# A change to a kernel

A Trainium2 kernel in raw Bass. Each change is traced through the code before it is run; then its result is given, and at the end why.

## The inputs

From the reference program:

~~~python
D_MODEL = 1024
BATCH = 1
SEQ = 512
DEPTH = 1
GRID_W = 64
CTX_LEN = 256
DA_HEADS = 4
DA_HEAD_DIM = 64
DA_V_DIM = 2 * DA_HEAD_DIM
DA_WIDTH = DA_HEADS * DA_V_DIM
HG_HEADS = 4
HG_HEAD_DIM = 128
HG_WIDTH = HG_HEADS * HG_HEAD_DIM
MIX_WIDTH = DA_WIDTH + HG_WIDTH
IN_WIDTH = 3 * DA_WIDTH + 5 * HG_WIDTH
SPLITS = (DA_WIDTH, 2 * DA_WIDTH, 3 * DA_WIDTH, 3 * DA_WIDTH + HG_WIDTH,
          3 * DA_WIDTH + 2 * HG_WIDTH, 3 * DA_WIDTH + 3 * HG_WIDTH, 3 * DA_WIDTH + 4 * HG_WIDTH)
CTX_KV_END = 3 * DA_WIDTH + 3 * HG_WIDTH
CTX_SPLITS = (DA_WIDTH, 2 * DA_WIDTH, 2 * DA_WIDTH + HG_WIDTH, 2 * DA_WIDTH + 2 * HG_WIDTH)
CHUNK = 64
Q_BLOCK = 128
N_EXPERTS = 16
CAPACITY_FACTOR = 2
EXPERT_FF = 1024
ROPE_THETA = 10000.0
NORM_EPS = 1e-6
N_MIXERS = 3
N_LAYERS_A = len(range(0, DEPTH, N_MIXERS))
N_LAYERS_B = len(range(1, DEPTH, N_MIXERS))
N_LAYERS_C = len(range(2, DEPTH, N_MIXERS))
RMS_EPS = 1e-6
D_FF = 4 * D_MODEL
CONV_W = 4
GDN_DK = 128
GDN_DV = 128
def setup_inputs(seed=0):
    out = dict(first_inputs(seed))
    for name, value in second_inputs(seed + 1).items():
        if name != "x":
            out[name + "_2"] = value
    return out
def setup_inputs(seed=0):
    import zlib
    import numpy as np
    out = dict(_drawn_inputs(seed))
    spreads = {}
    factors = {'norm_post_ffn': 3.047,
     'norm_mix_g_2': 3.326,
     'norm_mlp_g_2': 11.962,
     'gdn_o_norm_g_2': 18.12,
     'final_norm_g_2': 7.689}
    for name, (base, spread) in spreads.items():
        noise = np.random.default_rng([zlib.crc32(name.encode()), seed]).standard_normal(out[name].shape)
        drawn = base * np.exp(spread * noise) if base else spread * noise
        out[name] = jnp.asarray(drawn.astype(out[name].dtype))
    for name, factor in factors.items():
        out[name] = (out[name] * factor).astype(out[name].dtype)
    return out
~~~

## The kernel

This version passes the check below. Parts that the changes do not touch are left out, as marked.

~~~python
import math
import numpy as np
import concourse.bass as bass
import concourse.mybir as mybir
F32 = mybir.dt.float32
F32R = mybir.dt.float32r
U8 = mybir.dt.uint8
ALU = mybir.AluOpType
ACT = mybir.ActivationFunctionType
AX = mybir.AxisListType
P = 128
D = 1024
KD = D // P
T = 512
TC = 256
TT = T // P
CT = TC // P
TA = T + TC
AT = TA // P
COLS = 512
GRID_W = 64
HEADS = 4
# ... lines 23 to 26 left out
CAP = 2 * T // EXPERTS
# ... lines 28 to 31 left out
LEVELS = [1, 2, 4, 8, 16, 32, 64]
KB = 1024
V_C, V_CCTX, V_PREMIX, V_PREFFN, V_MIX2, V_MLP2, V_BADA, V_LB = 0, 8, 16, 24, 32, 40, 48, 96
V_ROWS = 112
# ... lines 36 to 40 left out
def shape_constants():
# ... lines 42 to 50 left out
    after = (i[:, None] > i[None, :]).astype(np.float32)
# ... lines 52 to 61 left out
    for L in LEVELS:
        b = i // L
# ... lines 64 to 76 left out
def allocate(nc):
    base = (nc.sbuf_base + 31) // 32 * 32
    def place(name, shape, at, dtype=F32):
        return nc.alloc_sbuf_tensor_at(name, shape, dtype, offset=base + at)
# ... lines 81 to 86 left out
    m.after = m.table[:, 3 * P:4 * P]
# ... lines 88 to 92 left out
    m.masks = place("masks", [P, 2 * len(LEVELS), P], at, U8)
    at += 2 * len(LEVELS) * P
    m.near_masks = place("near_masks", [P, len(LEVELS) - 1, P // 2], at, U8)
    at += (len(LEVELS) - 1) * P // 2
# ... lines 97 to 115 left out
    def arena(name, shape, kb, dtype=F32):
        size = int(np.prod(shape[1:])) * (1 if dtype == U8 else 4)
        assert kb * KB + size <= 122 * KB + 0, name
        return place(name, shape, work + int(kb * KB), dtype)
    def scratch(name, shape, kb, dtype=F32):
        return place(name, shape, kb * KB, dtype)
    def small(name, shape, at, dtype=F32):
        return place(name, shape, gates + at, dtype)
# ... lines 124 to 161 left out
def stream(eng, m, I, first, last, freed=None):
# ... lines 163 to 171 left out
def split_buffers(m, tag, places):
    return [[m.arena(f"{tag}_{n}{b}", [P, KD * P], kb + off, F32R) for n, off in (("hi", 0), ("lo", 4))]
            for b, kb in enumerate(places)]
def shaped(part, by_rows):
    return part[:, :].rearrange("p (k n) -> p k n", n=COLS if by_rows else P)
def product3(pe, out, a, b, start, stop):
    for i, (x, y) in enumerate(((a[0], b[0]), (a[0], b[1]), (a[1], b[0]))):
# ... lines 179 to 187 left out
def modulation(nc, m, I):
    rows = m.arena("vec_rows", [V_ROWS, P], 72)
# ... lines 190 to 217 left out
    with nc.Block() as block:
        @block.sync
        def _(sp):
            spans = [("c", V_C), ("norm_pre_mix", V_PREMIX), ("norm_pre_ffn", V_PREFFN),
                     ("norm_mix_g_2", V_MIX2), ("norm_mlp_g_2", V_MLP2), ("b_ada", V_BADA)]
            for name, at in spans:
                src = I[name].rearrange("o (k p) -> (o k) p", p=P)
                sp.dma_start(rows[at:at + src.shape[0], :], src).then_inc(rows_in, 16)
            sp.dma_start(rows[V_CCTX:V_CCTX + KD, :], I["c_ctx"].rearrange("(k p) -> k p", p=P)).then_inc(rows_in, 16)
            sp.dma_start(rows[V_LB:V_ROWS, :], I["hg_lower_bound"].rearrange("l d (h p) -> (l d h) p", p=P)).then_inc(rows_in, 16)
            sp.dma_start(conv_rows[:, :], I["gdn_conv_w_2"][0].rearrange("j (k p) -> (j k) p", p=P)).then_inc(rows_in, 16)
            sp.dma_start(m.table[:, :], I["k_table"]).then_inc(table_in, 16)
            sp.dma_start(x[:, 0:CT, :], I["ctx"][0].rearrange("(t p) d -> p t d", p=P)).then_inc(x_in[0], 16)
            sp.dma_start(x[:, CT:AT, :], I["x"][0].rearrange("(t p) d -> p t d", p=P)).then_inc(x_in[1], 16)
# ... lines 232 to 242 left out
        def _(pe):
            def turn(k):
# ... lines 245 to 248 left out
                for t in range(AT):
                    if k == 0:
                        pe.wait_ge(xn_ready, t + 1)
                    o = bank[:, b + 1, t * P:(t + 1) * P] if t < CT else bank[:, b, (t - CT) * P:(t - CT + 1) * P]
# ... lines 253 to 256 left out
            pe.transpose(bank[:, 0, 0:V_ROWS], rows[:, :], m.ident[0:V_ROWS, 0:V_ROWS])
# ... lines 258 to 275 left out
        def _(act):
            act.wait_ge(vecs_ready, 1)
            act.activation(sig[:, :], m.vecs[:, V_C:V_C + 16], ACT.Sigmoid).then_inc(sig_ready, 1)
            for t in range(AT):
                act.wait_ge(x_in[0 if t < CT else 1], 16)
# ... lines 281 to 286 left out
            for k in range(KD):
                act.wait_ge(turned, k + 1)
                act.activation(m.hT[:, k, 0:TC], bank[:, 5 + 2 * (k % 2), 0:TC], ACT.Copy).then_inc(ctx_out, 1)
        @block.vector
        def _(dve):
# ... lines 292 to 304 left out
            for k in range(KD):
                dve.wait_ge(turned, k + 1)
                dve.tensor_copy(m.hT[:, k, TC:TA], bank[:, 4 + 2 * (k % 2), :]).then_inc(lat_out, 1)
# ... lines 308 to 311 left out
            bias = m.vecs[:, V_BADA:V_BADA + 16].rearrange("p (g j) -> p g j", j=4).unsqueeze(3).to_broadcast([P, 4, 4, 2])
            link(dve.tensor_tensor(m.mod[:, 0:16, :].rearrange("p (g j) s -> p g j s", j=4), cols, bias, ALU.add))
            g = m.vecs[:, V_PREMIX:V_PREMIX + KD].unsqueeze(2).to_broadcast([P, KD, 2])
            dve.scalar_tensor_tensor(out=m.a1[:, :, :], in0=m.mod[:, 8:16, :], scalar=1.0, in1=g,
                                     op0=ALU.add, op1=ALU.mult)
def project_in(nc, m, I):
    bank = m.bank
    h = (m.arena("hT_hi", [P, KD, TA], 98, F32R), m.scratch("hT_lo", [P, KD, TA], 32, F32R))
# ... lines 320 to 325 left out
    for s, (name, major, ctx) in enumerate((("v", 0, 1), ("qT", 1, 0), ("kT", 1, 1), ("zf", 1, 1), ("zb", 1, 1),
                                            ("hv", 0, 1), ("hqT", 1, 0), ("hg", 0, 0))):
        dst = m.proj[name]
        off = 0 if ctx else TC
# ... lines 330 to 332 left out
        for i in range(4):
            if major:
                made = [len(units) + n for n in range(2 if ctx else 1)]
                units.append((TC, T, dst[:, i, TC - off:TC - off + T]))
                if ctx:
                    units.append((0, TC, dst[:, i, 0:TC]))
# ... lines 339 to 347 left out
    lat, ctx = slice(TC, TA), slice(0, TC)
# ... lines 349 to 360 left out
    full = 2 * len(LEVELS) * P
    wide_masks = m.arena("wide_masks", [P, full + (len(LEVELS) - 1) * P // 2], 32)
# ... lines 363 to 388 left out
    with nc.Block() as block:
        @block.sync
        def _(sp):
            for n, name in enumerate(("q1", "k1", "q2", "k2")):
# ... lines 393 to 396 left out
        def _(pe):
# ... lines 398 to 403 left out
            for q, (s, i, by_rows, made) in enumerate(quarters):
# ... lines 405 to 431 left out
        def _(pool):
# ... lines 433 to 435 left out
            for r, u in enumerate(turns):
# ... lines 437 to 548 left out
def attention(nc, m, I):
# ... lines 550 to 554 left out
    e = m.arena("exp_scores", [P, 2, 2, TA], 92)
    a = m.arena("softmax_diff", [P, 2, TA], 104)
    aT = m.arena("softmax_diff_T", [P, 2, TA], 110)
# ... lines 558 to 571 left out
    def scores(n, i):
        b = 3 * (n % 2)
        return bank[:, b:b + 3, :].rearrange("p a n -> p (a n)")[:, i * TA:(i + 1) * TA]
    pv = bank[:, 7, 2 * P:3 * P]
    with nc.Block() as block:
# ... lines 577 to 580 left out
        def _(pe):
            def turn(w):
# ... lines 583 to 587 left out
                for i, (b, first, count) in enumerate(HALVES):
# ... lines 589 to 591 left out
            def score(n):
# ... lines 593 to 595 left out
                for i, c0 in ((0, 0), (1, 0), (0, TC), (1, TC), (0, 2 * TC), (1, 2 * TC)):
                    c1 = c0 + TC
# ... lines 598 to 624 left out
        def _(act):
# ... lines 626 to 631 left out
            for n in range(N + 2):
                if n < N:
                    exp_of(n, 0)
                    exp_of(n, 1)
                if 1 <= n <= N:
                    w = n - 1
                    for i, (b, first, count) in enumerate(HALVES):
                        act.wait_ge(turned, 2 * w + i + 1)
                        act.activation(aT[:, w % 2, first * P:(first + count) * P], bank[:, b, 0:count * P], ACT.Copy).then_inc(diffT_ready, 1)
                if n % 2 == 0 and n < N:
                    d, h = divmod(n // 2, HEADS)
                    act.activation(m.kl[d][:, h, :], z[d][:, h, :], ACT.Identity, bias=m.ones[:, 0:1], scale=-1.0)
                if n >= 2:
                    w = n - 2
                    h, t = units[w]
                    act.wait_ge(pv_ready, w + 1)
                    act.activation(out[:, t, h * P:(h + 1) * P], pv, ACT.Copy, scale=ri[:, w, 0:1]).then_inc(pv_out, 1)
        @block.vector
        def _(dve):
            def bias_of(n, i):
                dve.wait_ge(scores_ready, n + 1)
                dve.tensor_reduce(mx[:, n, i:i + 1], scores(n, i), AX.X, ALU.max).then_inc(max_ready, 1)
                dve.wait_ge(max_ready, 2 * n + i + 1)
                dve.tensor_scalar(nb[:, n, i:i + 1], mx[:, n, i:i + 1], -SCALE, None, ALU.mult).then_inc(bias_ready, 1)
            def difference(n):
                dve.wait_ge(exp_ready, 2 * n + 2)
                dve.reciprocal(ri[:, n, :], rs[:, n, :]).then_inc(inv_ready, 1)
                dve.wait_ge(inv_ready, 2 * n + 1)
                dve.scalar_tensor_tensor(out=ratio[:, n, 0:1], in0=rs[:, n, 0:1], scalar=ri[:, n, 1:2], in1=m.neg_lam[:, :],
                                         op0=ALU.mult, op1=ALU.mult).then_inc(inv_ready, 1)
                dve.wait_ge(inv_ready, 2 * n + 2)
                if n >= 2:
                    dve.wait_ge(turned, 2 * (n - 1))
                dve.scalar_tensor_tensor(out=a[:, n % 2, :], in0=e[:, n % 2, 1, :], scalar=ratio[:, n, 0:1], in1=e[:, n % 2, 0, :],
                                         op0=ALU.mult, op1=ALU.add).then_inc(diff_ready, 1)
            for i in range(2):
                bias_of(0, i)
            for n in range(N):
                if n + 1 < N:
                    for i in range(2):
                        bias_of(n + 1, i)
                difference(n)
def recurrence(nc, m, I):
    bank, q, hv = m.bank, m.proj["hqT"], m.proj["hv"]
    z = (m.proj["zf"], m.proj["zb"])
    kl, qr, S = m.kl, m.qr, m.states
    nL = len(LEVELS)
    H = HEADS
    B = P // 2
    near = m.arena("h_near", [P, H * TT, B], 28)
    spare = [m.scratch("hg_total0", [P, H * TA // 2], 56), m.arena("hg_total1", [P, H * TA // 2], 112)]
    late = [m.arena(f"hg_late{d}", [P, H * TA // 8], 118 + 1.5 * d) for d in range(2)]
    m.rest_rows = m.arena("ada_rows2", [P, 2, COLS], 112)
    bias = m.small("ada_bias_rows", [P, 2, COLS], 4 * KB)
    norm = m.arena("ada_norm_rows", [P, 2, COLS], 24)
    rest_done = m.sem("rest_done")
    squares = m.arena("da_square", [P, P], 121)
    squared = m.sem("da_squared")
    bias_set, bias_in, bias_added = m.sem("ada_bias_set"), m.sem("ada_bias_in"), m.sem("ada_bias_added")
    kT = [m.arena(f"hkT{d}", [P, AT, COLS], 32 + 12 * d) for d in range(2)]
    sides = ((1, 0), (0, 1))
    orders = ([0, 1, 2, 3, 4], [1, 0, 5, 4, 3])
    turns = [(d, c) for d in range(2) for c in orders[d]]
    gains = [(d, j) for d in range(2) for j in range(len(orders[d]))]
    cross = nL - 1
    gain_bank = (0, 1, 6, 7, 4, 5, 2, 3, 0, 1)
    def total(d, l):
        if l >= 4:
            at = H * TA // 8 - H * TA // 2 ** (l - 1)
            return late[d][:, at:at + H * TA // 2 ** l]
        src = (z[d][:, :, :].rearrange("p h t -> p (h t)"), spare[d], z[d][:, :, :].rearrange("p h t -> p (h t)"), spare[d])[l]
        return src[:, 0:H * TA // LEVELS[l]]
    def halves(t, L):
        return t[:, :, :].rearrange("p h t -> p (h t)").rearrange("p (n two l) -> p n two l", two=2, l=L)
    def lat_halves(t, L):
        return t[:, :, :].rearrange("p h (n two l) -> p h n two l", two=2, l=L)
    def cut(h):
        return slice(h * P, (h + 1) * P)
    def pair(l):
        b = 2 * (l % 3)
        return bank[:, b:b + 2, :].rearrange("p a n -> p (a n)").rearrange("p (u n) -> p u n", n=B)
    diag_bank = bank[:, 6:8, :].rearrange("p a n -> p (a n)").rearrange("p (u n) -> p u n", n=B)
# ... lines 714 to 719 stand in the diff
    state = [m.sem(f"state_ready{d}") for d in range(2)]
    with nc.Block() as block:
        @block.sync
        def _(sp):
            sp.wait_ge(bias_set, 2)
            for g in range(8):
                at = (2 * D + g * COLS)
                q = 32 * (g % 4)
                sp.dma_start(bias[q:q + 1, g // 4, :], I["b_ada"][0:1, at:at + COLS]).then_inc(bias_in, 16)
            for g, name, at in ((0, "norm_post_mix", 0), (1, "norm_post_mix", COLS), (6, "norm_post_ffn", 0), (7, "norm_post_ffn", COLS)):
                q = 32 * (g % 4)
                sp.dma_start(norm[q:q + 1, g // 4, :], I[name][0:1, at:at + COLS]).then_inc(bias_in, 16)
            stream(sp, m, I, S_REST + 2, S_EXP, lambda s: (rest_done, s - S_REST + 1))
            sp.wait_ge(bias_in, 12 * 16)
        @block.gpsimd
# ... lines 735 to 740 stand in the diff
                src = total(d, l).rearrange("p (n two) -> p n two", two=2)
                if l:
# ... lines 743 to 748 stand in the diff
                rows = lat_halves(qr[d], L)[:, :, :, qh, :]
                far = total(d, l).rearrange("p (h n two) -> p h n two", h=H, two=2)[:, :, TC // (2 * L):, kh:kh + 1]
                dve.wait_ge(q_side[d], l + 1)
# ... lines 752 to 762 stand in the diff
                    dve.wait_ge(read_out, l)
                mask = m.near_masks[:, l, :].unsqueeze(1).to_broadcast([P, H * TT, B])
                dve.copy_predicated(near[:, :, :], mask, pair(l)).then_inc(read_out, 1)
            for d in range(2):
                dve.tensor_tensor(qr[d][:, :, :], q[:, :, :], z[d][:, :, TC:TA], ALU.mult).then_inc(q_side[d], 1)
            for l, L in enumerate(LEVELS):
                for d in range(2):
                    grow_total(d, l)
                for d in range(2):
                    dve.wait_ge(product[d], l + 1)
                    if d == 0 and l == 0:
                        dve.wait_ge(diag, 1)
                    if l:
                        dve.wait_ge(total_ready[d], l)
                    grow_key(d, l, L)
                    grow_query(d, l, L)
                if l < cross:
                    read(l)
            dve.wait_ge(rest_done, 8)
            dve.wait_ge(bias_in, 12 * 16)
            dve.tensor_tensor(m.rest_rows[:, :, :], bank[:, 6:8, :], bias[:, :, :], ALU.add).then_inc(bias_added, 1)
            dve.wait_ge(bias_added, 1)
            dve.tensor_tensor(m.rest_rows[:, :, :], m.rest_rows[:, :, :], norm[:, :, :], ALU.mult).then_inc(bias_added, 1)
            for n, (d, j) in enumerate(gains):
                dve.wait_ge(gain, n + 1)
                b = gain_bank[n]
                if j == 0:
                    dve.tensor_copy(S[d][:, 0], bank[:, b, :]).then_inc(state[d], 1)
                    continue
                if j == 1:
                    dve.wait_ge(total_ready[d], nL)
                dve.wait_ge(state[d], j)
                for h in range(H):
                    at = h * AT + orders[d][j]
                    ins = dve.scalar_tensor_tensor(out=S[d][:, j, cut(h)], in0=S[d][:, j - 1, cut(h)], scalar=total(d, nL)[:, at:at + 1],
                                                   in1=bank[:, b, cut(h)], op0=ALU.mult, op1=ALU.add)
                ins.then_inc(state[d], 1)
        @block.tensor
        def _(pe):
            def levels(l, L, d):
                qh, kh = sides[d]
                out = pair(l)
                for h in range(H):
                    for c in range(TT):
                        u = h * TT + c
                        if L < B:
                            for i in range(2):
                                at = c * P + i * B
                                mm = pe.matmul(out[i * B:(i + 1) * B, u, :].rearrange("p (n two l) -> p n two l", two=2, l=L)[:, :, qh, :],
                                               kl[d][:, h, TC + at:TC + at + B],
                                               qr[d][:, h, at:at + B].rearrange("p (n two l) -> p n two l", two=2, l=L)[:, :, qh, :],
                                               start=True, stop=True)
                        else:
                            t, s = c * P + qh * B, c * P + kh * B
                            mm = pe.matmul(out[kh * B:(kh + 1) * B, u, :], kl[d][:, h, TC + s:TC + s + B],
                                           qr[d][:, h, t:t + B], start=True, stop=True)
                mm.then_inc(product[d], 1)
            def diagonal():
                for h in range(H):
                    for c in range(TT):
                        for d in range(2):
                            for i in range(2):
                                at = c * P + i * B
                                mm = pe.matmul(diag_bank[i * B:(i + 1) * B, h * TT + c, :], kl[d][:, h, TC + at:TC + at + B],
                                               q[:, h, at:at + B], start=(d == 0), stop=(d == 1), skip_group_check=True)
                mm.then_inc(diag, 1)
            diagonal()
            for l, L in enumerate(LEVELS):
                for d in range(2):
                    pe.wait_ge(q_side[d], l + 1)
                    if l:
                        pe.wait_ge(k_side[d], l)
                    if l >= 3:
                        pe.wait_ge(read_out, l - 2)
                    levels(l, L, d)
                if l == 0:
                    pe.wait_ge(diag_out, 1)
                for j in ((0, 1), (2,), (3,), (4,), (5,), (6,), (7,))[l]:
# ... lines 841 to 847 stand in the diff
                    pe.wait_ge(kT_ready, g - 3)
                for h in range(H):
                    mm = pe.transpose(bank[:, b, cut(h)], kl[d][:, h, cut(c)], m.ident)
                mm.then_inc(k_turned, 1)
            for n, (d, j) in enumerate(gains):
                pe.wait_ge(kT_ready, min(n + 3, len(turns)))
                if n == 0:
                    pe.wait_ge(cross_out, 2)
                if n == 2:
                    pe.wait_ge(bias_added, 1)
                if n >= 8:
                    pe.wait_ge(state[0], n - 7)
                c = orders[d][j]
                for h in range(H):
                    mm = pe.matmul(bank[:, gain_bank[n], cut(h)], kT[d][:, c, cut(h)], hv[:, c, cut(h)], start=True, stop=True)
                mm.then_inc(gain, 1)
        @block.scalar
        def _(act):
            act.wait_ge(diag, 1)
            act.activation(near[:, :, :], diag_bank, ACT.Copy).then_inc(diag_out, 1)
            for t in range(TT):
                for h in range(HEADS):
                    n = t * HEADS + h
                    if n:
                        act.wait_ge(squared, n)
                    act.activation(squares[:, :], m.mix_da[:, t, h * P:(h + 1) * P], ACT.Square, accum_out=m.da_ss[:, t, h:h + 1]).then_inc(squared, 1)
            for d in range(2):
                qh, kh = sides[d]
                act.wait_ge(product[d], nL)
                act.activation(m.scores[kh * B:(kh + 1) * B, :, :].rearrange("p h (c n) -> p (h c) n", n=P)[:, :, qh * B:(qh + 1) * B],
                               pair(cross)[kh * B:(kh + 1) * B], ACT.Copy).then_inc(cross_out, 1)
            for g, (d, c) in enumerate(turns):
                act.wait_ge(k_turned, g + 1)
                if c == orders[d][0]:
                    act.wait_ge(total_ready[d], 4)
                    act.wait_ge(q_side[d], 4)
                act.activation(kT[d][:, c, :], bank[:, 2 + g % 4, :], ACT.Copy).then_inc(kT_ready, 1)
            act.wait_ge(read_out, cross)
            for i in range(2):
                act.activation(m.scores[i * B:(i + 1) * B, :, :].rearrange("p h (c n) -> p (h c) n", n=P)[:, :, i * B:(i + 1) * B],
                               near[i * B:(i + 1) * B], ACT.Copy)
def mix_outputs(nc, m, I):
    bank, hv, hg, da = m.bank, m.proj["hv"], m.proj["hg"], m.mix_da
    sq = m.scratch("mix_square", [P, 2, COLS], 56)
    o = m.scratch("mix_o", [P, 2, COLS], 60)
    sel = m.cos.rearrange("p (g n) -> p g n", g=4)
    sel_ready, gates_ready, gates_out, cols_ready, quarter_in = [
        m.sem(f"rest_{n}") for n in ("sel_ready", "gates", "gates_out", "cols", "quarter_in")]
    mod_ready = m.sem("rest_mod")
    sd = m.arena("mix_sd", [P, TT + 1, TT * HEADS], 120)
    ss = m.arena("mix_ss", [P, TT, HEADS], 120.5)
    rstd = m.arena("mix_rstd", [P, TT + 1, TT * HEADS], 121)
    o_ready, squared, summed, rooted, inverse, scaled = [
        m.sem(f"mix_{n}") for n in ("o_ready", "squared", "summed", "rooted", "inverse", "scaled")]
    da_rooted, da_inverse = m.sem("mix_da_rooted"), m.sem("mix_da_inverse")
    weights_in = m.sem("mix_weights_in")
    w = m.arena("mix_norm_w", [P, 2], 119.5)
    def heads(v):
        return v.rearrange("p (h v) -> p h v", v=P)
    def wide(v):
        return v.unsqueeze(2).to_broadcast([P, HEADS, P])
    with nc.Block() as block:
        @block.sync
        def _(sp):
            sp.dma_start(w[:, 0:1], I["da_subln"].rearrange("o p -> p o")).then_inc(weights_in, 16)
            sp.dma_start(w[:, 1:2], I["hg_norm"].rearrange("o p -> p o")).then_inc(weights_in, 16)
            sp.dma_start(m.vecs[:, V_PREFFN:V_PREFFN + KD].rearrange("p (r j) -> p r j", r=2),
                         I["norm_pre_ffn"][0, :].rearrange("(r p j) -> p r j", r=2, j=4)).then_inc(quarter_in, 16)
            sp.wait_ge(weights_in, 32)
        @block.tensor
        def _(pe):
            for c in range(TT):
                lat = slice(c * P, (c + 1) * P)
                for h in range(HEADS):
                    cut = slice(h * P, (h + 1) * P)
                    pe.matmul(bank[:, c, cut], m.scores[:, h, lat], hv[:, CT + c, cut], start=True, stop=False)
                    pe.matmul(bank[:, c, cut], m.qr[0][:, h, lat], m.states[0][:, 1 + c, cut], start=False, stop=False)
                    mm = pe.matmul(bank[:, c, cut], m.qr[1][:, h, lat], m.states[1][:, 1 + TT - 1 - c, cut], start=False, stop=True)
                mm.then_inc(o_ready, 1)
            pe.wait_ge(sel_ready, 1)
# ... lines 928 to 953 left out
        def _(dve):
            dve.tensor_copy(sel, m.ident.rearrange("p (g n) -> p g n", g=4)[:, :, 0:1].to_broadcast([P, 4, P])).then_inc(sel_ready, 1)
# ... lines 956 to 959 left out
            dve.tensor_tensor(both, both, rstd[:, TT, :].unsqueeze(2).to_broadcast([P, TT * HEADS, P]), ALU.mult)
            for c in range(TT + 1):
# ... lines 962 to 964 left out
                if c:
# ... lines 966 to 972 left out
                    if n == 0:
                        dve.wait_ge(weights_in, 32)
                        dve.tensor_scalar(m.mix_w[:, 0:HEADS], w[:, 0:1].to_broadcast([P, HEADS]), 1.0 - LAMBDA_INIT, None, ALU.mult)
                        dve.tensor_copy(m.mix_w[:, HEADS:2 * HEADS], w[:, 1:2].to_broadcast([P, HEADS]))
# ... lines 977 to 985 left out
def turn_features(nc, m, tag, sources, dst, scale=None, shift=None, loads=None):
# ... lines 987 to 989 left out
    with nc.Block() as block:
# ... lines 991 to 995 left out
        def _(pe):
            for k, tiles in enumerate(sources):
                for t, src in enumerate(tiles):
# ... lines 999 to 1026 left out
def norm_steps(m, tag, x, xn, st, gate=None, gated=None, weight=None, quarters=False):
# ... lines 1028 to 1034 left out
    def total(t):
        return bank[:, 2 * t:2 * t + 2, :].rearrange("p a n -> p (a n)")
# ... lines 1037 to 1065 left out
    def dve_add(dve, t):
        if gate is None:
            dve.wait_ge(n.ready, 2 * t + 2)
            dve.tensor_tensor(x[:, t, :], x[:, t, :], total(t), ALU.add).then_inc(n.added, 1)
# ... lines 1070 to 1222 left out
def route(nc, m, I):
# ... lines 1224 to 1242 left out
    with nc.Block() as block:
# ... lines 1244 to 1265 left out
        def _(dve):
# ... lines 1267 to 1270 left out
            dve.tensor_tensor(lg[:, :, :], raw, st[:, 0, :].unsqueeze(2).to_broadcast([P, TT, E]), ALU.subtract).then_inc(logit_less, 1)
# ... lines 1272 to 1274 left out
            dve.tensor_tensor(aff[:, :, :], ex[:, :, :], st[:, 2, :].unsqueeze(2).to_broadcast([P, TT, E]), ALU.mult).then_inc(aff_ready, 1)
# ... lines 1276 to 1389 left out
def experts(nc, m, I):
    bank = m.bank
    H = CAP
# ... lines 1393 to 1417 left out
    at = {slab: S_EXP + n for n, slab in enumerate(EXPERT_SLABS)}
# ... lines 1419 to 1424 left out
    with nc.Block() as block:
# ... lines 1426 to 1433 left out
        def _(pe):
# ... lines 1435 to 1449 left out
            def up_product(e, name, b, part_ready, ready):
                for r in range(2):
                    s = at[name, e, r]
                    slab_wait(pe, m, s)
                    for k in range(4):
                        for half in range(2):
                            mm = pe.matmul(bank[half * H:(half + 1) * H, b, :], xin[:, 4 * r + k, (e % 2) * H:(e % 2 + 1) * H],
# ... lines 1457 to 1464 left out
            def down_product(e):
# ... lines 1466 to 1468 left out
                for r in range(2):
                    s = at["d", e, r]
                    slab_wait(pe, m, s)
                    for k in range(4):
                        for half in range(2):
                            mm = pe.matmul(bank[half * H:(half + 1) * H, 7, :], hidT[:, k, r * H:(r + 1) * H],
# ... lines 1475 to 1515 left out
        def _(act):
            def take_in(i):
# ... lines 1518 to 1526 left out
                for r in range(2):
                    for half in range(2):
                        act.activation(m.slot_aff[half * H:(half + 1) * H, 2 * i + r:2 * i + r + 1],
                                       bank[r * H:(r + 1) * H, 3, r:r + 1], ACT.Copy).then_inc(slot_aff_ready, 1)
            take_in(0)
            for e in range(EXPERTS + 1):
# ... lines 1533 to 1544 left out
                if e:
# ... lines 1546 to 1549 left out
                    for half in range(2):
                        act.activation(m.y[0][r * H:(r + 1) * H, half * COLS:(half + 1) * COLS], bank[half * H:(half + 1) * H, 7, :],
# ... lines 1552 to 1554 left out
        def _(dve):
            def mark(i):
                if i:
                    dve.wait_ge(onehot_used, i)
                dve.tensor_tensor(m.onehot[:, :, :].rearrange("p t (e c) -> p t e c", c=H),
                                  m.slot.unsqueeze(1).unsqueeze(1).to_broadcast([P, TT, 2, H]),
                                  m.posT[:, :, 2 * i:2 * i + 2].unsqueeze(3).to_broadcast([P, TT, 2, H]),
# ... lines 1562 to 1582 left out
            for e in range(EXPERTS + 1):
# ... lines 1584 to 1600 left out
                if e:
                    i, r = divmod(e - 1, 2)
                    for half in range(2):
                        dst = slice(r * H, (r + 1) * H), slice(half * COLS, (half + 1) * COLS)
                        dve.wait_ge(y_hi, 2 * (e - 1) + half + 1)
                        dve.tensor_tensor(m.y[1][dst], bank[half * H:(half + 1) * H, 7, :], m.y[0][dst], ALU.subtract).then_inc(y_lo, 1)
            tail.vector(dve)
def gdn_project(nc, m, I):
# ... lines 1609 to 1633 left out
    with nc.Block() as block:
# ... lines 1635 to 1688 left out
        def _(dve):
# ... lines 1690 to 1697 left out
            for u in range(QKV):
                x, a = bank[:, u % 8, :], acc[:, u % 2, :]
                if u == AHEAD + 2:
                    dve.wait_ge(rates_out, 1)
                    dve.wait_ge(rb_in, 32)
                    dve.tensor_tensor(tm[:, 0], m.rates[:, :, 0:GH], rb[:, 1, :].unsqueeze(1).to_broadcast([P, TT, GH]), ALU.add).then_inc(softplus, 1)
# ... lines 1704 to 1707 left out
                if u == AHEAD + 5:
# ... lines 1709 to 1714 left out
                    dve.tensor_tensor(m.g[:, :, :], tm[:, 0], rb[:, 0, :].unsqueeze(1).to_broadcast([P, TT, GH]), ALU.mult)
# ... lines 1716 to 1777 left out
def gdn_pairs(nc, m, I):
# ... lines 1779 to 1828 left out
    with nc.Block() as block:
        @block.gpsimd
        def _(pool):
            def after_of(p):
# ... lines 1833 to 1835 left out
                pool.tensor_tensor(heads(gm[:, p % 2, :]), m.after.unsqueeze(1).to_broadcast([P, 4, P]),
                                   m.g[:, c, hs].unsqueeze(2).to_broadcast([P, 4, P]), ALU.mult).then_inc(gm_ready, 1)
            def mask(p):
                b = pair(p)[2]
                pool.wait_ge(dots_read, 2 * p + 2)
                pool.tensor_tensor(m.qkT[:, b], m.qkT[:, b], m.upto.unsqueeze(1).to_broadcast([P, 4, P]), ALU.mult).then_inc(masked, 1)
            after_of(0)
            after_of(1)
            for p in range(NP):
                hh, c, b, hs = pair(p)
                pool.wait_ge(beta_ready, hh + 1)
                pool.tensor_tensor(m.negA[:, b], m.after.unsqueeze(1).to_broadcast([P, 4, P]),
                                   m.neg_beta[:, c, hs].unsqueeze(2).to_broadcast([P, 4, P]), ALU.mult).then_inc(nb_ready, 1)
# ... lines 1849 to 1853 left out
        def _(pe):
            def turn(n):
# ... lines 1856 to 1866 left out
                if kind == G:
                    for t in range(TT):
                        for i, tri in enumerate((m.upto, m.after, m.ones[:, :])):
# ... lines 1870 to 1939 left out
        def _(dve):
            link = chain(dve, step)
            def take(n):
# ... lines 1943 to 1945 left out
                if kind == V:
                    dve.wait_ge(turned, count((K, Q, V), n + 1))
                    dve.tensor_tensor(tokens(m.vtok, h), unit_bank(n),
                                      beta_len[:, :, h:h + 1].to_broadcast([P, TT, P]), ALU.mult).then_inc(v_out, 1)
# ... lines 1950 to 1962 left out
            dve.tensor_copy(m.inv_upper.rearrange("p c g s n -> p (c g s) n"),
                            m.inv_ident[:, :].unsqueeze(1).to_broadcast([P, TT * GH, B]))
# ... lines 1965 to 1995 left out
def gdn_inverse(nc, m, I):
# ... lines 1997 to 2003 left out
    masks = m.arena("inv_masks", [P, len(LEVELS), B], 120.5, U8)
# ... lines 2005 to 2008 left out
    last = len(LEVELS) - 1
# ... lines 2010 to 2025 left out
    with nc.Block() as block:
# ... lines 2027 to 2030 left out
        def _(pool):
            for d in range(2):
                pool.tensor_copy(masks[half(d), :, :], m.masks[half(d), 0:len(LEVELS), half(d)]).then_inc(masks_set, 1)
            pool.wait_ge(masks_set, 2)
            pool.tensor_tensor(m.qkT[:, NB - 1], m.qkT[:, NB - 1], m.upto.unsqueeze(1).to_broadcast([P, 4, P]), ALU.mult).then_inc(last_masked, 1)
# ... lines 2036 to 2039 left out
            for t in range(TT):
# ... lines 2041 to 2044 left out
                pool.tensor_tensor(heads, heads, w[:, :].unsqueeze(1).to_broadcast([P, GH, P]), ALU.mult)
# ... lines 2046 to 2137 left out
        def _(dve):
            dve.wait_ge(masks_set, 2)
            for r, (l, c) in enumerate(rounds):
                dve.wait_ge(delta, r + 1)
                if l < last:
                    if r >= TT:
                        dve.wait_ge(lower_ready, r - TT + 1)
                    dve.copy_predicated(upper[:, c].rearrange("p g s n -> p s g n"),
                                        masks[:, l].unsqueeze(1).unsqueeze(1).to_broadcast([P, 2, G, B]),
# ... lines 2147 to 2150 left out
def gdn_scan(nc, m, I):
    bank = m.bank
    NB = TT * 2
    S = m.arena("gdn_state", [P, 2, COLS], 112)
# ... lines 2155 to 2163 left out
    with nc.Block() as block:
# ... lines 2165 to 2226 left out
        def _(dve):
            for c in range(TT):
# ... lines 2229 to 2238 left out
                for g in range(2):
                    n = 2 * c + g
                    dve.wait_ge(new_ready, n + 1)
                    dve.tensor_tensor(late[:, g, :].rearrange("p (h n) -> p h n", h=4),
                                      bank[:, 4 + g, :].rearrange("p (h n) -> p h n", h=4),
                                      m.decays[:, 1, c, 4 * g:4 * g + 4].unsqueeze(2).to_broadcast([P, 4, P]),
# ... lines 2245 to 2412 left out
def mlp(nc, m, I, out):
# ... lines 2414 to 2435 left out
        return sum(n is None for _, _, _, n in quarters[:q])
    with nc.Block() as block:
# ... lines 2438 to 2447 left out
        def _(pe):
            for u in range(AHEAD):
                ahead_product(pe, m, u, [shaped(b, False) for b in bufs[u]], h_parts, slice(T // 2, T)).then_inc(used, 1)
            for q, (s, i, g, n) in list(enumerate(quarters))[AHEAD:]:
# ... lines 2452 to 2471 left out
        def _(act):
# ... lines 2473 to 2477 left out
            for q, (s, i, g, n) in enumerate(quarters):
# ... lines 2479 to 2506 left out
        def _(dve):
# ... lines 2508 to 2512 left out
            for q, (s, i, g, n) in enumerate(quarters):
# ... lines 2514 to 2551 left out
def build(nc, I, out, stop=None, dump=None):
    m = allocate(nc)
    m.slab_loaded = [nc.alloc_semaphore(f"slab_loaded{i}") for i in range(SLOTS + 1)]
    m.slabs = [m.ring[:, i] for i in range(RING)] + [
        m.arena(f"expert_slab{i}", [P, KD, COLS], kb)[:, :, :] for i, kb in enumerate((0, 16, 106, 32, 64))]
    m.xn1 = m.arena("xn1", [P, AT, D], 24)
    m.hT = m.arena("hT", [P, KD, TA], 60)
    m.proj = {
        "qT": m.arena("qT", [P, HEADS, T], 0), "kT": m.arena("kT", [P, HEADS, TA], 8),
        "v": m.arena("v", [P, AT, COLS], 20), "zf": m.arena("zf", [P, HEADS, TA], 32),
        "zb": m.arena("zb", [P, HEADS, TA], 44), "hv": m.arena("hv", [P, AT, COLS], 56),
# ... lines 2563 to 2569 left out
    m.kl = (m.scratch("hk0", [P, HEADS, TA], 32), m.scratch("hk1", [P, HEADS, TA], 44))
# ... lines 2571 to 2603 left out
    def sem(name):
        held.append(nc.alloc_semaphore(name))
        return held[-1]
    m.sem = sem
# ... lines 2608 to 2627 left out
def kernel(**inputs):
# ... lines 2629 to 2633 left out
    I = {name: nc.dram_tensor(name, a.shape, mybir.dt.from_np(a.dtype), kind="ExternalInput").ap()
# ... lines 2635 to 2639 left out
~~~

## The check

Each version is built for the chip and then run in the instruction-level simulator with its race detector on. The run must end, and the outputs must be finite and agree with the reference within bounds. A version can fail by a data race, a semaphore race, a deadlock, NaN or inf, wrong values, a read of memory that it has not written, or a refusal by the build. The simulator fills memory that was never written with NaN and refuses most reads of bytes that still belong to an earlier tile.

## Change 1, to the kernel above

~~~diff
--- before.py
+++ after.py
@@ -714,6 +714,7 @@
     diag, diag_out, read_out, cross_out = m.sem("h_diag"), m.sem("h_diag_out"), m.sem("h_read_out"), m.sem("h_cross_out")
     q_side = [m.sem(f"q_side{d}") for d in range(2)]
     k_side = [m.sem(f"k_side{d}") for d in range(2)]
+    k_ctx = [m.sem(f"k_context{d}") for d in range(2)]
     product = [m.sem(f"h_product{d}") for d in range(2)]
     total_ready = [m.sem(f"h_total{d}") for d in range(2)]
     k_turned, kT_ready, gain = m.sem("hk_turned"), m.sem("hkT_ready"), m.sem("state_gain")
@@ -735,6 +736,15 @@
         def _(pool):
             pool.memset(bias[:, :, :], 0.0).then_inc(bias_set, 1)
             pool.memset(norm[:, :, :], 1.0).then_inc(bias_set, 1)
+            for l, L in enumerate(LEVELS):
+                for d in range(2):
+                    qh, kh = sides[d]
+                    rows = kl[d][:, :, 0:TC].rearrange("p h (n two l) -> p h n two l", two=2, l=L)[:, :, :, kh, :]
+                    far = total(d, l).rearrange("p (h n two) -> p h n two", h=H, two=2)[:, :, 0:TC // (2 * L), qh:qh + 1]
+                    if l:
+                        pool.wait_ge(total_ready[d], l)
+                        pool.wait_ge(k_ctx[d], l)
+                    pool.tensor_tensor(rows, rows, far.to_broadcast([P, H, far.shape[2], L]), ALU.mult).then_inc(k_ctx[d], 1)
         @block.vector
         def _(dve):
             def grow_total(d, l):
@@ -743,6 +753,8 @@
                     dve.wait_ge(total_ready[d], l)
                     dve.wait_ge(k_side[d], l)
                     dve.wait_ge(q_side[d], l + 1)
+                    if l < 3:
+                        dve.wait_ge(k_ctx[d], l)
                 dve.tensor_tensor(total(d, l + 1), src[:, :, 0], src[:, :, 1], ALU.mult).then_inc(total_ready[d], 1)
             def grow_query(d, l, L):
                 qh, kh = sides[d]
@@ -752,11 +764,11 @@
                 dve.tensor_tensor(rows, rows, far.to_broadcast([P, H, far.shape[2], L]), ALU.mult).then_inc(q_side[d], 1)
             def grow_key(d, l, L):
                 qh, kh = sides[d]
-                rows = halves(kl[d], L)[:, :, kh, :]
-                far = total(d, l).rearrange("p (n two) -> p n two", two=2)[:, :, qh:qh + 1]
+                rows = kl[d][:, :, TC:TA].rearrange("p h (n two l) -> p h n two l", two=2, l=L)[:, :, :, kh, :]
+                far = total(d, l).rearrange("p (h n two) -> p h n two", h=H, two=2)[:, :, TC // (2 * L):, qh:qh + 1]
                 if l:
                     dve.wait_ge(k_side[d], l)
-                dve.tensor_tensor(rows, rows, far.to_broadcast([P, far.shape[1], L]), ALU.mult).then_inc(k_side[d], 1)
+                dve.tensor_tensor(rows, rows, far.to_broadcast([P, H, far.shape[2], L]), ALU.mult).then_inc(k_side[d], 1)
             def read(l):
                 dve.wait_ge(diag_out, 1)
                 if l:
@@ -841,7 +853,7 @@
                     slab_wait(pe, m, S_REST + j)
                     ada_rows(pe, m, 6, m.ring[:, slot_of(S_REST + j)].rearrange("p a b -> p (a b)"), 8, j, 0, 7).then_inc(rest_done, 1)
             for g, (d, c) in enumerate(turns):
-                pe.wait_ge(k_side[d], nL)
+                pe.wait_ge(k_ctx[d] if c < CT else k_side[d], nL)
                 b = 2 + g % 4
                 pe.wait_ge(read_out, cross)
                 if g >= 4:
~~~

### Trace

1. The diff, hunk by hunk.
   - New semaphores `k_ctx[0..1]`.
   - GpSimd gains 7 levels × 2 directions of `tensor_tensor`. Each works in place on `kl[d][:, :, 0:TC]` and reads `total(d, l)`.
   - `grow_total` gains `wait_ge(k_ctx[d], l)` for l = 1, 2.
   - `grow_key` shrinks to columns `TC:TA`, with a per-head view of `total(d, l)`.
   - PE's turn loop waits on `k_ctx[d]` for c < 2 and on `k_side[d]` otherwise.

2. Shapes. H = 4, TA = 768, TC = 256.
   - Level 0: GpSimd's `rows` is [P, 4, 128, 1]. `far` comes from 3072 totals viewed as h=4, n=384, two=2, with n in 0:128.
   - Level 3 (L = 8): `rows` is [P, 4, 16, 8]. Totals number 384, so 96 per head and n = 48, cut to 0:16.
   - Level 6 (L = 64): totals number 48, so 12 per head and n = 6. GpSimd takes 0:2 and DVE takes 2:6, against latent `rows` [P, 4, 4, 64].
   - The old flat pairing never crossed a head, because 768 is divisible by 128. The products are therefore the same ones, split at column 256. All operands are SBUF, which GpSimd may access, and the view has the same rank as the one in `grow_query`. Values and bounds agree.

3. Do the two engines collide on `kl`? GpSimd touches columns 0:256 of each head and DVE touches 256:768. PE's `levels` reads `TC + at` onward only. The column sets are disjoint. Successive GpSimd levels are ordered by `pool.wait_ge(k_ctx[d], l)`, which also meets the Trainium skill's GPSIMD reference warning that consecutive Pool instructions are not a barrier between cores. This closes.

4. Could the waits form a cycle?
   - GpSimd level l needs `total_ready[d] >= l`, produced by `grow_total(d, l-1)`.
   - That call needs at most `k_ctx[d] >= l-1`, from GpSimd level l-2.
   - Example: `grow_total(d, 2)` needs `k_ctx` 2, meaning levels 0 and 1 are done, and these need only `total_ready` 1.
   - `k_ctx[d]` reaches 7 after level 6, which needs `total_ready` 6.
   - PE's turns come after all its levels, and DVE's loop does not wait for the turns. No cycle.
   - `k_ctx[d]` has one producer, which waits on its own previous count, so every wait has one meaning.

5. Who overwrites a total while GpSimd may still read it? `total` places level 0 in `z[d]`, level 1 in `spare[d]`, level 2 in `z[d]`, level 3 in `spare[d]`, and levels 4 to 7 in `late[d]` at float offsets 0, 192, 288, 336.
   - `grow_total(d, 1)` writes level 2 over level 0 and waits `k_ctx >= 1`. GpSimd level 0 has completed.
   - `grow_total(d, 2)` writes level 3 over level 1 and waits `k_ctx >= 2`. GpSimd level 1 has completed.
   - `grow_total(d, 3)` and later calls write separate parts of `late[d]`, so the `l < 3` condition is enough among the totals themselves.

6. Other tenants of `z[d]`: `kT[d]` is an arena at 32 + 12·d KiB, the same places as `zf` (32) and `zb` (44). ACT writes `kT[0]` first at c = 0.
   - GpSimd reads: PE's turn g = 0 waits `k_ctx[0] >= 7`, and ACT waits `k_turned`. For d = 1 the first turn is c = 1, which waits `k_ctx[1] >= 7`. Closed.
   - DVE reads: the first turn no longer waits `k_side[d] >= 7`. The last use of `z[d]` by `grow_key` is level 2, and PE's level loop has already waited `k_side[d] >= 6` at l = 6. ACT also waits `total_ready[d] >= 4` and `q_side[d] >= 4`. Closed.

7. Other tenants of `spare[d]`. `spare[1]` is `m.arena("hg_total1", [P, H * TA // 2], 112)`: 1536 floats, 6144 bytes, arena 112 to 118 KiB. `m.rest_rows = m.arena("ada_rows2", [P, 2, COLS], 112)` takes 4096 bytes, 112 to 116 KiB. `total(1, 3)` is `spare[1][:, 0:384]`, the first 1536 bytes at 112 KiB. It lies wholly inside `rest_rows`.

8. What orders GpSimd's level-3 read for d = 1 before DVE's write of `rest_rows`?
   - The reader is `pool.tensor_tensor(rows, rows, far...)` at l = 3, d = 1, which raises `k_ctx[1]` from 3 to 4. A wait for at least 4 is needed on DVE's path.
   - DVE's own `k_ctx` waits are for 1 and 2 only, because of `if l < 3`.
   - Before the write, DVE waits `rest_done >= 8` and `bias_in >= 192`. `bias_in` comes from SP's loads, which depend on `bias_set`, raised by GpSimd's two memsets before its level loop.
   - `rest_done` comes from `ada_rows` products on PE inside its level loop. The printed PE waits before them are `q_side`, `k_side`, `read_out`, `diag_out` and slab arrival. DVE or ACT produces the first four, and the slabs are freed through `rest_done`.
   - `product` comes from PE's `levels`, which has the same waits. PE's first wait on `k_ctx` stands in the turn loop, after all `rest_done` increments.
   - ACT's `near` copy and squares wait on nothing from GpSimd.
   So no chain leads from the level-3 read to the write.

9. Did the old code have an order here? The level-3 read was made by DVE's `grow_key(1, 3)`, which raised `k_side[1]`. The next `grow_total(1, 4)` waited `k_side[1] >= 4` on DVE itself, so the later write was ordered. Moving the context share to GpSimd removed that order for columns 0:256. GpSimd has to be at level 3 or earlier when DVE reaches the write. The engines run independently, and after level 2 nothing makes DVE keep pace with GpSimd.

10. Remaining places. `spare[0]` is scratch at 56 KiB, and no printed line of this block writes it anew. `late[0]` and `late[1]` occupy 118 to 119.5 and 119.5 to 121 KiB, while `squares` starts at 121. PE's reads of `kl` columns 0:256 are covered by `k_ctx[d] >= 7`, and latent tiles by `k_side[d] >= 7`.

11. Weighing. Shapes, values, progress and the `z` reuse hold. One pair is left with no order: GpSimd's read of `total(1, 3)` at 112 KiB against DVE's first write of `m.rest_rows` over the same bytes. A detector that follows semaphore order should report it even if the timing happens to be kind. Wrong values would need GpSimd to lag far behind, so they are the less likely first sign. The forecast is a data race on `spare[1]` / `rest_rows`.

Verdict before the run: it fails with a data race (chance of passing: 5 in 100).

### Result

The version failed with a data race.

~~~text
RaceCondition: Single-core race (core 0)
WRITE(ada_rows2_3002) without proper synchronization with prior op READ(hg_total1_2999) which is Pool instruction #28, but this WRITE is only synchronized with Pool instructions through #24.
Prior Instruction I-3064 :  PL TensorTensor wait:S[k_context1]>=3 out=[dt.float32@hk1_85_set+8:[[3072, 128], [768, 4], [16, 16], [1, 8]]] in=[dt.float32@hk1_85_set+8:[[3072, 128], [768, 4], [16, 16], [1, 8]], dt.float32@hg_total1_2999_set:[[1536, 128], [96, 4], [2, 16], [0, 8]]] op=AluOpType.mult  update:S[k_context1]++1
Current Instruction I-3241 : DVE TensorTensor wait:S[ada_bias_in]>=192 out=[dt.float32@ada_rows2_3002_set:[[1024, 128], [1, 1024]]] in=[dt.float32@bank_set+3072:[[4096, 128], [1, 1024]], dt.float32@ada_bias_rows_3003_set:[[1024, 128], [1, 1024]]] op=AluOpType.add  update:S[ada_bias_added]++1
~~~

## Trying a fix

Step 8 found it: Pool I-3064 is the level-3, d = 1 read of `hg_total1`, and DVE I-3241 writes `ada_rows2` without waiting for `k_ctx[1]` to reach 4. Dropping `if l < 3:` makes `grow_total(1, 4)` supply that wait, where `k_side[1]` once did.

~~~diff
--- before.py
+++ after.py
@@ -754,6 +754,5 @@
                     dve.wait_ge(k_side[d], l)
                     dve.wait_ge(q_side[d], l + 1)
-                    if l < 3:
-                        dve.wait_ge(k_ctx[d], l)
+                    dve.wait_ge(k_ctx[d], l)
                 dve.tensor_tensor(total(d, l + 1), src[:, :, 0], src[:, :, 1], ALU.mult).then_inc(total_ready[d], 1)
             def grow_query(d, l, L):
~~~

DVE waits for `k_ctx[1] >= 4` before level 5 of the totals, hence before `rest_rows`. GpSimd level l - 1 needs only `total_ready[d] >= l - 1`, so the longer waits form no cycle and no count changes. The same waits also put later writers behind GpSimd's reads of `z` and `spare`. The remaining risk is a left-out placement that overlaps `late` or the context columns of `kl`. Passing is likely. Chance of passing: 88 in 100.

The patched version passed the check.

The pass confirms that the wait without `if l < 3:` orders the level-3 read before `rest_rows`; the patched version was not run on a chip. It adds more order than needed: by the printed lines, of the eight waits it adds (levels 3 to 6 in both directions), only a wait for at least 4 on `k_ctx[1]` was missing. "needs only `total_ready[d] >= l - 1`" is false: GpSimd also waits for its own `k_ctx[d]`. The forecast's named risk concerned left-out placements.

## Why change 1 failed

The rule, from the Trainium skill's architecture overview, is that engines run independently and unsynchronised access to one memory is a real hazard. Before the change DVE itself read `total(1, 3)` in `grow_key`, and `grow_total(1, 4)` waited `k_side[1]` >= 4. A chip is exposed too: a late Pool would multiply context keys by ada rows (not run).

The trace in hindsight. Steps 7 and 8 decided it: the 112 KiB overlap, then the missing wait for 4 on `k_ctx[1]`. Step 9 correctly names the `k_side[1]` wait that had protected the read. The pass of the patched version agrees, for the simulator, with the disjoint columns of step 3 and the late-buffer and turn checks of step 10. It does not test alone step 5's finding that `l < 3` is enough among the totals, nor step 6's closure for GpSimd's reads, since the patched version waits at every level after 0. Step 8 took the `rest_done` chain from printed waits, with `ada_rows` and `slab_wait` bodies left out; the message bears it out.

To carry over. When reads of a temporary move to another engine, find every later tenant of its bytes, under other names too, and check that its first writer is ordered, by its own wait or through a chain of waits, after every moved read of those bytes. Where the bytes have another tenant, a guard covering only reuse within the temporary's own levels is not enough.
